# Gated linear recurrence layer, then delta-rule attention layer, with normalised output

A Trainium2 kernel in Tile, and a series of changes to it. Each change is traced through the code, then its result is given.

The kernel runs a two-layer trunk over 2048 tokens of width 1024, in two units of 1024 tokens cut into 512-column chunks. Each call of `products` makes a float32 projection from three products of high and low halves, 24 matmuls into one PSUM tile of tag `mm`. Generators spawned on `Weave` emit the instructions: a modelled clock for each engine and two kinds of wait, `Event` and `Slots`, decide the order in which the code writes them. After the first n, a `Slots` request for a tag with n buffers is granted only once the token n places earlier has been put back. Tile then places the tiles and adds the semaphores between engines.

## The inputs

The reference program's inputs, by name, type and shape:

~~~text
x: float32 [1, 2048, 1024]
c: float32 [1, 1024]
ada_w: float32 [2, 1024, 3072]
ada_b: float32 [2, 3072]
norm_g: float32 [2, 1024]
final_g: float32 [1024]
lru_in_w: float32 [1, 1024, 2048]
lru_conv_w: float32 [1, 4, 1024]
lru_conv_b: float32 [1, 1024]
lru_gate_w: float32 [1, 2, 8, 128, 128]
lru_gate_b: float32 [1, 2, 1024]
lru_lambda: float32 [1, 1024]
lru_out_w: float32 [1, 1024, 1024]
gdn_in_w: float32 [1, 1024, 4112]
gdn_conv_w: float32 [1, 4, 3072]
gdn_a_log: float32 [1, 8]
gdn_dt_bias: float32 [1, 8]
gdn_onorm_g: float32 [1, 128]
gdn_out_w: float32 [1, 1024, 1024]
~~~

## The kernel

This version passes the check below. Parts that the changes do not touch are left out, as marked.

~~~python
from contextlib import ExitStack
import concourse.bass as bass
import concourse.tile as tile
from concourse import mybir
from concourse._compat import with_exitstack
from concourse.masks import make_identity
F32 = mybir.dt.float32
F32R = mybir.dt.float32r
BF16 = mybir.dt.bfloat16
AF = mybir.ActivationFunctionType
ALU = mybir.AluOpType
S = 2048
D = 1024
P = 128
KT = D // P
T = 1024
NU = S // T
TC = 512
NTC = T // TC
TB = TC // P
NB = T // P
NH = 8
ZS = ((1, 1, 1, 1, 1, 0, 0, 3), (1, 1, 1, 1, 1, 0, 0, 3))
AHEAD = 8
KINDS = "kvq"
TP = 5
TURN = 2
BLK = 2
KTN, QTN = 6, 4
EPS = 1e-6
class Event:
    t = None
    value = None
class Slots:
    def __init__(self, n):
        self.n, self.taken, self.freed = n, 0, {}
class Hold:
    def __init__(self, weave, slots, token, n):
        self.weave, self.slots, self.token, self.n = weave, slots, token, n
    def done(self):
        self.n -= 1
        if self.n == 0:
            self.weave.put(self.slots, self.token)
class Thread:
    def __init__(self, gen, prio, t):
        self.gen, self.prio, self.t, self.want = gen, prio, t, None
class Weave:
    SEEN = 0.92
    LAG = {"pe": 0.23, "act": 0.3, "dve": 0.3, "pool": 0.25}
    def __init__(self):
        self.free = dict.fromkeys(("pe", "act", "dve", "pool", "sp", "dma"), 0.0)
        self.threads = []
        self.now = 0.0
    def spawn(self, gen, prio, delay=0.0):
        th = Thread(gen, prio, self.now + delay)
        self.threads.append(th)
        self.advance(th, None)
    def advance(self, th, value):
        self.now = th.t
        try:
            th.want = th.gen.send(value)
        except StopIteration:
            self.threads.remove(th)
    def put(self, slots, token):
        slots.freed[token] = self.now
    def set(self, event, value=True):
        event.t, event.value = self.now, value
    def start(self, th):
        w = th.want
        if isinstance(w, Event):
            return None if w.t is None else max(th.t, w.t)
        if isinstance(w, Slots):
            last = w.taken - w.n
            if last < 0:
                return th.t
            return max(th.t, w.freed[last]) if last in w.freed else None
        return max(th.t, self.free.get(w[0], 0.0))
# ... lines 78 to 103 left out
def trunk_kernel(ctx, tc, x, c, ada_w, ada_b, ada_c, norm_c, final_g, w1, cw1, cb1, gate_w, gate_b, lam, ow1,
# ... lines 105 to 107 left out
    PSUM = bass.MemoryType.PSUM
    dram = ctx.enter_context(tc.tile_pool(name="dram", bufs=1, space=bass.MemoryType.DRAM))
    cp = ctx.enter_context(tc.tile_pool(name="cp", bufs=1))
    hp = ctx.enter_context(tc.tile_pool(name="hp", bufs=1))
    xp = ctx.enter_context(tc.tile_pool(name="xp", bufs=2))
    ps = ctx.enter_context(tc.tile_pool(name="ps", bufs=2, space=PSUM))
    pools = {}
    y_d = dram.tile([D, S], F32, name="y_d")
    x1_d = dram.tile([S, D], F32, name="x1_d")
    z_d = dram.tile([D, S], F32, name="z_d")
    o_d = dram.tile([S // P, P, KT, 4, 32], F32, name="o_d")
    gate_d = dram.tile([1, D], F32, name="gate_d")
    def f(ap):
        return ap.bitcast(F32)
    def flat(ap):
        return ap.rearrange("p a b -> p (a b)")
    ident = cp.tile([P, P], F32, name="ident")
    make_identity(nc, ident)
    ones = cp.tile([P, P], F32, name="ones")
    pool.memset(ones, 1.0)
    mhalf = cp.tile([P, 16], F32, name="mhalf")
    pool.memset(mhalf, -0.5)
    upper = cp.tile([P, P], F32, name="upper")
# ... lines 131 to 133 left out
    lstrict = cp.tile([P, P], F32R, name="lstrict")
    with tc.tile_pool(name="tri", bufs=1) as tri:
        low = tri.tile([P, P], F32, name="low")
# ... lines 137 to 140 left out
    fold = cp.tile([32, 32], F32, name="fold")
    pool.memset(fold, 0.0)
    pool.tensor_tensor(fold[:, 0:16], ident[0:32, 0:16], ident[0:32, 16:32], ALU.add)
    c_col = cp.tile([P, KT], F32, name="c_col")
    cond = cp.tile([P, 2, 2, KT], F32, name="cond")
    sp2 = cp.tile([P, KT], F32, name="sp2")
    sp4n = cp.tile([P, KT], F32, name="sp4n")
    aexp = cp.tile([P, NH], F32, name="aexp")
    cw1_s = cp.tile([P, KT, 4], F32, name="cw1_s")
    cb1_s = cp.tile([P, KT], F32, name="cb1_s")
    gb_s = cp.tile([P, 2, KT], F32, name="gb_s")
    cw2_s = cp.tile([P, 24, 4], F32, name="cw2_s")
    onorm_s = cp.tile([P, 1], F32, name="onorm_s")
    dtb_s = cp.tile([P, NH], F32, name="dtb_s")
    carry1 = cp.tile([P, KT, 4], F32, name="carry1")
    hcar = cp.tile([P, KT], F32, name="hcar")
    carry2 = cp.tile([P, 24, 4], F32, name="carry2")
    states = [cp.tile([P, P], F32, name=f"state{h}") for h in range(NH)]
    tags = {"hf": ("xp", 2), "b4": ("xp", 4), "tt": ("xp", 2), "raw": ("xp", 2), "whi": ("xp", 2), "wlo": ("xp", 2),
            "ss": ("xp", 4), "rs": ("xp", 4)}
    tags |= {f"tf{n}": ("l1", 1) for n in range(6)}
    tags |= {t: ("ps", 2) for t in ("mm", "tp", "c", "d")}
    tags |= {t: ("l1", n) for t, n in {"xe1": 2, "xf1": 2, "tg": 4, "th": 2, "tz": 2, "gw": 1, "gh": 1, "gl": 1, "ada": 1, "ng": 1}.items()}
    tags |= {"yf": ("o1", 1), "yh": ("o1", 2), "yl": ("o1", 2), "xr": ("o1", 2), "g1": ("o1", 1)}
    tags |= {t: ("l2", n) for t, n in {
        "xe": 2, "xf": 2, "kt": KTN, "qt": QTN, "vt": 2, "ec": 2, "eh": 1, "el": 1, "ac": 4, "atn": 4, "kd": 4, "vn": 4,
        "rq": 4, "nk": 4, "oo": 2, "tblk": 1, "ttmp": 1, "tf": 2, "zt": 2, "t2": 2, "yt": 2, "so": 2, "ro": 2,
        "ssk": 2, "ssq": 2, "rk": 2, "cc": 2, "junk": 1, "ab": 1, "gin": 1, "gg": 1, "spe": 1, "spd": 1, "beta": 2,
        "gs": 2, "eg": 2}.items()}
    for t in ("xe", "xf", "vt", "ec", "eh", "el", "ab", "gin", "gg", "spe", "spd"):
        tags[t] = ("l2a", tags[t][1])
    tags |= {"g2": ("o2a", 1), "fg": ("o2a", 1), "xta": ("o2a", 2)}
    tags |= {"oh": ("o2", 3), "ol": ("o2", 3), "xt": ("o2", 4), "ot": ("o2", 2)}
    slots = {t: Slots(n) for t, (_, n) in tags.items()}
    slots["turn"] = Slots(TURN)
    pools.update(xp=xp, ps=ps)
    phase, early = ExitStack(), ExitStack()
    def enter(*names):
        for name in names:
            if name.endswith("a"):
                pools[name] = early.enter_context(tc.tile_pool(name=name, bufs=1, side="right"))
            else:
                pools[name] = phase.enter_context(tc.tile_pool(name=name, bufs=1))
    def tile_(shape, tag, name, dtype=F32):
        p, n = tags[tag]
        return pools[p].tile(shape, dtype, tag=tag, name=name, bufs=n)
    w = Weave()
    events = {}
    def ev(*key):
        return events.setdefault(key, Event())
    def put(tag, token):
        w.put(slots[tag], token)
    STT, EV, CP, TR, MM, M4 = 0.665, 0.605, 0.48, 0.109, 0.2163, 0.218
    KB = 1024
    def rsqrt(out, ssq, mul, n):
        pool.tensor_scalar(ssq, ssq, mul, EPS, ALU.mult, ALU.add)
        pool.tensor_tensor(out, ssq, mhalf[:, 0:n], ALU.pow)
    def softplus(out, src, e, d):
# ... lines 199 to 211 left out
        dve.scalar_tensor_tensor(out, src, 0.0, m, ALU.max, ALU.add)
    def finish_columns(layer, part, d, src):
        sl = slice(4 * d, 4 * d + 4)
        cl = cond[:, layer, part, sl]
        yield "dve", 0.08, 0.13
        dve.tensor_tensor(cl, src, ada_s[:, layer, part, sl], ALU.add)
        if part == 1:
            yield "dve", 0.08
            dve.scalar_tensor_tensor(cl, cl, 1.0, norm_s[:, layer, sl], ALU.add, ALU.mult)
        w.set(ev("cond", layer, part, d))
    def columns_of(acc, pt):
        for q in range(4):
            pe.matmul(pt[:, q:q + 1], lhsT=acc[:, q * P:(q + 1) * P], rhs=ones[:, 0:1], start=True, stop=True)
    FIRST = ((1, 0), (0, 0), (1, 1), (0, 1))
    def first_loads_thread():
        yield ev("small")
        for n, (part, d) in enumerate(FIRST):
# ... lines 229 to 231 left out
            raw = p.tile([P, KT, TC], F32, tag=f"h{'hl'[n % 2]}{'BC'[n // 2]}", name=f"ada{n}")
# ... lines 233 to 238 left out
    def arrive_thread(event, value=True):
        yield "none", w.free["dma"] + w.SEEN - w.now
        w.set(event, value)
# ... lines 242 to 258 left out
    def first_pe_thread():
        c_bc, ttok = yield ev("cbc")
        for n in (0, 2):
            raw = yield ev("adaraw", n)
            ctok = yield slots["c"]
            pt = ps.tile([P, TC], F32, tag="c", name="adaps")
# ... lines 265 to 280 left out
    def first_dve_thread():
        yield ev("c")
        for n in (1, 3):
# ... lines 284 to 295 left out
            pt = ps.tile([P, 4], F32, tag="c", name="adac")
# ... lines 297 to 326 left out
    def row_halves_thread(parts):
        row = tile_([P, D], "g1", "gate0")
        yield ev("gw", 0, 2)
        for layer, part, d in parts:
# ... lines 331 to 347 left out
            pt = ps.tile([P, TC], F32, tag="tp", name="adapt")
# ... lines 349 to 373 left out
        w.set(ev("gates"))
    def scale_thread(xt, done):
        stok = yield slots["ss"]
        rtok = yield slots["rs"]
# ... lines 378 to 391 left out
    def half_tiles(key, slot):
        p = pools["hc"] if slot == "C" else hp
        hh, hl = (p.tile([P, KT, TC], F32R, tag=f"h{q}{slot}", name=f"h{q}_{key[0]}") for q in "hl")
        w.set(ev("tiles", key), (hh, hl))
        return hh, hl
    def norm_thread(key, layer, src, t0, slot, before, after, xtags=("b4",) * TB, htag="hf"):
# ... lines 398 to 413 left out
        for k in range(KT):
# ... lines 415 to 417 left out
            pt = ps.tile([P, TC], F32, tag=bank, name="tph")
# ... lines 419 to 423 left out
        for _, tag, tok in xts:
            put(tag, tok)
    def turn_thread(key, t_d, xt, tok, ttok, b):
        yield from scale_thread(xt, ev("scaled", key, b))
        for d in range(2):
# ... lines 429 to 441 left out
    def turned_thread(key, layer, src, t0, slot, before, between, after):
        for e in before:
            yield e
        t_d = dram.tile([KT, P, TC], F32, tag="xt_d", name="xt_d", bufs=2)
# ... lines 446 to 464 left out
    def reload_thread(key, t_d):
        for k in range(KT // 2):
            tok = yield slots["b4"]
            yield "sp", 512 * KB, False
            xk = tile_([P, 2, TC], "b4", "xk")
            sp.dma_start(out=xk, in_=t_d[2 * k:2 * k + 2].rearrange("k p t -> p k t"))
            w.spawn(arrive_thread(ev("xk", key, k), (xk, Hold(w, slots["b4"], tok, 2))), 0)
        w.set(ev("loaded", key))
    def later(gen):
        yield "none", w.free["dma"] + w.SEEN - w.now
        yield from gen
    def split_thread(layer, pt, release_, hh, hl, k, done, tag):
        for part in (1, 0):
            yield ev("cond", layer, part, k // 4)
# ... lines 479 to 498 left out
    def pair(a, b):
        return [(p, i) for i in range(NTC) for p in (a, b)]
# ... lines 501 to 514 left out
    def panel_load(name, p):
        layer, kind, h = p
        n = ("xz" if layer == 1 else "qkvz").index(kind) * KT + h
        rtok = yield slots["raw"]
        yield "sp", 512 * KB, False
        raw = tile_([P, KT, P], "raw", f"raw{n}")
        sp.dma_start(out=raw, in_=(w1 if layer == 1 else w2)[n])
        w.spawn(arrive_thread(ev("raw", name, p)), 0)
        return raw, rtok
    def panels_thread():
        yield ev("adaissue", 2)
        ahead = []
        for name, panels, _ in plans:
            for m, p in enumerate(panels):
                if m == 2 and name == ("in2", 0):
                    yield ev("owt", 1, 1)
                    yield ev("gates")
                if m == 0 and name == ("in1", 0):
                    for q in panels[0:2]:
                        ahead.append((yield from panel_load(name, q)))
                    w.set(ev("firstpanels"))
                if m in (2, len(panels) - 1) or m < 2 and name != ("in1", 0):
                    if name == ("in1", 0):
                        yield ev("adaissue", 3)
                    ahead.append((yield from panel_load(name, p)))
                htok = yield slots["whi"]
                ltok = yield slots["wlo"]
                if not ahead:
                    ahead.append((yield from panel_load(name, p)))
                raw, rtok = ahead.pop(0)
                yield ev("raw", name, p)
                yield "act", 0.95
                hi = tile_([P, KT, P], "whi", "whi", F32R)
                act.copy(hi, raw)
                yield "pool", 2.3
                lo = tile_([P, KT, P], "wlo", "wlo", F32R)
                pool.tensor_tensor(lo, raw, f(hi), ALU.subtract)
                put("raw", rtok)
                w.set(ev("w", name, p), (hi, lo, htok, ltok))
    def products(pt, lhs, rhs, wait=None):
        for k in range(KT):
            if wait is not None:
                yield wait(k)
            for n, (a, b) in enumerate(((0, 0), (0, 1), (1, 0))):
                yield "pe", MM, 0.0
                pe.matmul(pt, lhsT=lhs[a][:, k, :], rhs=rhs[b][:, k, :], start=(k == 0 and n == 0),
                          stop=(k == KT - 1 and n == 2))
    def job(name, jobs, n):
        u = name[1]
        p, i = jobs[n]
        layer, kind, m = p
        hi, lo, htok, ltok = yield ev("w", name, p)
        h = yield ev("tiles", (name, i))
        if layer == 2 and kind != "z":
            rtok = yield slots[kind + "t"]
        mtok = yield slots["mm"]
        pt = ps.tile([P, TC], F32, tag="mm", name="mm")
        yield from products(pt, (hi, lo), h, (lambda k: ev("split", (name, i), k)))
        if all(q != p for q, _ in jobs[n + 1:]):
            put("whi", htok)
            put("wlo", ltok)
        if layer == 1:
            w.spawn((conv1_thread if kind == "x" else z1_thread)(u, m, i, pt, mtok), 2, 0.2)
        elif kind == "z":
            w.spawn(zgate_thread(u, m, i, pt, mtok), 6, 0.2)
        else:
            w.spawn(conv2_thread(u, kind, m, i, pt, mtok, rtok), 5, 0.2)
        if all(j != i for _, j in jobs[n + 1:]):
            w.set(ev("free", name, i))
        w.set(ev("job", name, n))
    def project_thread():
        for name, panels, jobs in plans:
            if name == ("out1",):
                yield from out1_jobs()
                continue
            for n in range(len(jobs)):
                if name == ("in1", 0) and n < 2:
                    w.spawn(job(name, jobs, n), 8 + n)
                    if n == 1:
                        yield ev("job", name, 0)
                        yield ev("job", name, 1)
                else:
                    yield from job(name, jobs, n)
        yield from out2_jobs()
    def taps(xe, xf, wc):
        for j in range(1, 4):
            yield "dve", STT, 0.13 if j < 3 else 0.27
            dve.scalar_tensor_tensor(xf, xe[:, 1 + j:1 + j + TC], wc[:, j:j + 1], xf, ALU.mult, ALU.add)
    def extend(xe, pt, mtok, carry, key, g):
        if g == 0:
            yield "pool", 0.1
            pool.memset(xe[:, 0:4], 0.0)
        else:
            yield ev("carry", key, g - 1)
            yield "pool", 0.14
            pool.tensor_copy(out=xe[:, 0:4], in_=carry)
        yield "act", CP
        act.copy(xe[:, 4:4 + TC], pt)
        put("mm", mtok)
        yield "pool", 0.14, 0.0
        pool.tensor_copy(out=carry, in_=xe[:, TC:TC + 4])
        w.set(ev("carry", key, g))
    def conv1_thread(u, n, i, pt, mtok):
        etok = yield slots["xe1"]
        xe = tile_([P, TC + 4], "xe1", "xe1")
        yield ev("columns")
        yield from extend(xe, pt, mtok, carry1[:, n, :], ("x", n), u * NTC + i)
        ftok = yield slots["xf1"]
        yield "pool", 0.76
        xf = tile_([P, TC], "xf1", "xf1")
        pool.tensor_scalar(xf, xe[:, 1:1 + TC], cw1_s[:, n, 0:1], cb1_s[:, n:n + 1], ALU.mult, ALU.add)
        yield from taps(xe, xf, cw1_s[:, n, :])
        put("xe1", etok)
        w.set(ev("xf", u, n, i), (xf, ftok))
    def z1_thread(u, n, i, pt, mtok):
        ztok = yield slots["tz"]
        yield "act", CP
        tz = tile_([P, TC], "tz", "tz")
        act.activation(tz, pt, AF.Tanh, scale=0.5)
        yield "dve", EV
        dve.scalar_tensor_tensor(tz, tz, 1.0, pt, ALU.add, ALU.mult)
        put("mm", mtok)
        w.set(ev("tz", u, n, i), (tz, ztok))
    def gates_thread(u, n, i):
        xf, ftok = yield ev("xf", u, n, i)
        gh, gl = yield ev("gw", u, n)
        etok = yield slots["xe1"]
        ltok = yield slots["xr"]
        yield "act", CP
        xh = tile_([P, TC], "xe1", "xh", F32R)
        act.copy(xh, xf)
        yield "dve", EV
        xl = tile_([P, TC], "xr", "xl", F32R)
        dve.tensor_tensor(xl, xf, f(xh), ALU.subtract)
        for g in range(2):
            ctok = yield slots["c"]
            yield "pe", 3 * MM
            pg = ps.tile([P, TC], F32, tag="c", name="pg")
            for q, (a, b) in enumerate(((gh, xh), (gh, xl), (gl, xh))):
# ... lines 654 to 656 left out
        put("xr", ltok)
        w.set(ev("gated", u, n, i))
        tr, rtok = yield ev("gate1", u, n, i, 0)
        ti, itok = yield ev("gate1", u, n, i, 1)
        htok = yield slots["th"]
        yield "act", 0.71, 0.0
        th = tile_([P, TC], "th", "th")
        act.activation(th, tr, AF.Tanh, bias=sp2[:, n:n + 1], scale=sp2[:, n:n + 1])
        yield "act", 0.71
        act.activation(tr, tr, AF.Exp, bias=sp4n[:, n:n + 1], scale=sp4n[:, n:n + 1])
# ... lines 667 to 698 left out
    def gate_thread(u, n, i, g, pg, ctok):
        tok = yield slots["tg"]
        yield "act", 0.6
        tg = tile_([P, TC], "tg", "tg")
        act.activation(tg, pg, AF.Tanh, bias=gb_s[:, g, n:n + 1], scale=0.5)
        put("c", ctok)
        w.set(ev("gate1", u, n, i, g), (tg, tok))
# ... lines 706 to 728 left out
    def out_weights_thread(key, src, d, scale, slot, before, after):
# ... lines 730 to 732 left out
        hi, lo = (p.tile([P, KT, TC], F32R, tag=f"h{q}{slot}", name=f"o{q}_{key}") for q in "hl")
# ... lines 734 to 743 left out
        w.set(ev("owt", key, d), (hi, lo))
    def out_split_thread(key, d, k, raw, rtok, scale, hi, lo, after):
        for e in after:
            yield e
        yield "act", 0.95
        act.activation(hi[:, k:k + 2, :], raw, AF.Copy, scale=scale)
        yield "dve", 1.2
        dve.scalar_tensor_tensor(lo[:, k:k + 2, :], raw, scale, f(hi[:, k:k + 2, :]), ALU.mult, ALU.subtract)
        put("raw", rtok)
        w.set(ev("ow", key, d, k))
# ... lines 754 to 772 left out
    def out1_jobs():
        nb = S // P
        jobs = [(b + q, d) for b in range(0, nb, 2) for d in range(2) for q in range(2)]
        for b, d in jobs:
# ... lines 777 to 779 left out
            pt = ps.tile([P, TC], F32, tag="mm", name="mmo")
            yield from products(pt, (yh, yl), ow, (lambda k: ev("ow", 1, d, k // 2 * 2)))
            if d == 1:
                put("yh", htok)
                put("yl", ltok)
            w.spawn(residual1_thread(b, d, pt, mtok), 3, 0.2)
            if b == nb - 1:
                w.set(ev("free", "out1", d))
    def residual1_thread(b, d, pt, mtok):
        xr, xtok = yield ev("xr", b, d)
        row = yield ev("gate", 0, d)
        yield "dve", EV
        dve.tensor_tensor(pt, pt, row[:, d * TC:(d + 1) * TC], ALU.mult)
        yield "dve", EV
        dve.tensor_tensor(xr, pt, xr, ALU.add)
        put("mm", mtok)
        yield "sp", 256 * KB
        sp.dma_start(out=x1_d[b * P:(b + 1) * P, d * TC:(d + 1) * TC], in_=xr)
        put("xr", xtok)
        w.set(ev("x1", b, d))
    def xr_thread():
        for i in range(NTC):
            yield ev("gated", NU - 1, KT - 1, i)
        nb = S // P
        for b, d in [(b + q, d) for b in range(0, nb, 2) for d in range(2) for q in range(2)]:
            xtok = yield slots["xr"]
            yield "sp", 256 * KB
            xr = tile_([P, TC], "xr", "xr")
            sp.dma_start(out=xr, in_=x[b * P:(b + 1) * P, d * TC:(d + 1) * TC])
            w.set(ev("xr", b, d), (xr, xtok))
    def phase1_end_thread():
        for b in range(S // P):
            for d in range(2):
                yield ev("x1", b, d)
        phase.close()
        enter("l2", "l2a")
        w.set(ev("l2"))
    def conv2_thread(u, kind, h, i, pt, mtok, rtok):
        yield ev("l2")
        idx = "qkv".index(kind) * NH + h
        etok = yield slots["xe"]
        xe = tile_([P, TC + 4], "xe", "xe")
        yield from extend(xe, pt, mtok, carry2[:, idx, :], (kind, h), u * NTC + i)
        ftok = yield slots["xf"]
        yield "pool", 0.68
        xf = tile_([P, TC], "xf", "xf")
        pool.tensor_scalar(xf, xe[:, 1:1 + TC], cw2_s[:, idx, 0:1], 0.0, ALU.mult, ALU.add)
        yield from taps(xe, xf, cw2_s[:, idx, :])
        put("xe", etok)
        ttok = yield slots["tt"]
        yield "act", 0.53
        tt = tile_([P, TC], "tt", "tt")
        act.activation(tt, xf, AF.Tanh)
        yield "dve", EV
        r = tile_([P, TC], kind + "t", kind + "t")
        dve.scalar_tensor_tensor(r, tt, 1.0, xf, ALU.add, ALU.mult)
        put("xf", ftok)
        put("tt", ttok)
        w.set(ev(kind, u, h, i), (r, rtok))
    def zgate_thread(u, h, i, pt, mtok):
        ttok = yield slots["tt"]
        yield "act", CP
        tz = tile_([P, TC], "tt", "tz")
        act.activation(tz, pt, AF.Tanh, scale=0.5)
        yield "dve", EV
        dve.scalar_tensor_tensor(tz, tz, 1.0, pt, ALU.add, ALU.mult)
        put("mm", mtok)
        yield "sp", 256 * KB
        sp.dma_start(out=z_d[h * P:(h + 1) * P, u * T + i * TC:u * T + (i + 1) * TC], in_=tz)
        put("tt", ttok)
        w.set(ev("zd", u, h, i))
    def decay_thread(u):
        yield ev("tiles", (("in2", u), 0))
        ttok = yield slots["tt"]
        yield "sp", 64 * KB
        wraw = tile_([P, KT, 16], "tt", "wabr")
# ... lines 856 to 864 left out
        for i in range(NTC):
# ... lines 866 to 869 left out
            pab = ps.tile([32, TC], F32, tag="c", name="pab")
# ... lines 871 to 882 left out
            pb = ps.tile([P, TB, 32], F32, tag="tp", name="pb")
# ... lines 884 to 907 left out
        pgc = ps.tile([P, 2, NB * NH], F32, tag="tp", name="pgc")
# ... lines 909 to 915 left out
    def key_thread(u, h, i):
# ... lines 917 to 920 left out
        pd = ps.tile([P, TB, P], F32, tag="c", name="pd")
# ... lines 922 to 939 left out
        pk = ps.tile([P, TB, P], F32, tag="tp", name="pk")
# ... lines 941 to 971 left out
        pkk = ps.tile([P, TB, P], F32, tag="tp", name="pkk")
# ... lines 973 to 981 left out
        if i == 0:
            blk_d = dram.tile([NB * 4, 32, 32], F32, tag="blk_d", name="blk_d", bufs=2)
# ... lines 984 to 1020 left out
    def tokens_of(ap, name):
        htok = yield slots["hf"]
        yield "dve", EV
        tb = tile_([P, TB * 4, 32], "hf", "tb")
        dve.transpose(out=tb, in_=ap.rearrange("p (a i) -> p a i", i=32))
        t_d = dram.tile([TB, P, P], F32, tag=name, name=name, bufs=4)
        dst = t_d.rearrange("b (c j) (r i) -> r j (b c) i", j=32, i=32)
        for r in range(4):
            yield "sp", 64 * KB, r == 3
            sp.dma_start(out=dst[r], in_=tb[32 * r:32 * r + 32])
        put("hf", htok)
        return t_d
# ... lines 1033 to 1046 left out
    def query_thread(u, h, i):
# ... lines 1048 to 1050 left out
        pqk = ps.tile([P, TB, P], F32, tag="tp", name="pqk")
# ... lines 1052 to 1064 left out
    def inverses_thread(u, h):
# ... lines 1066 to 1094 left out
        tt_d = dram.tile([NB * 4, 32, 32], F32, tag="tt_d", name="tt_d", bufs=2)
# ... lines 1096 to 1100 left out
    def levels_thread(u, h):
        tt_d = yield ev("tt", u, h)
        acs = []
        for i in range(NTC):
            acs.append((yield ev("key", u, h, i))[2])
            for b in range(4):
                yield "sp", 16 * KB, i == NTC - 1 and b == 3
                q0 = b * NB + i * TB
                sp.dma_start(out=acs[i][32 * b:32 * b + 32, :, 32 * b:32 * b + 32],
                             in_=tt_d[q0:q0 + TB].rearrange("c j i -> j c i"))
        chunks = [(i, b, acs[i][:, b, :]) for i in range(NTC) for b in range(TB)]
        ftok = yield slots["tf"]
        yield "pool", 0.2
        tf = tile_([P, NTC, TB, 64], "tf", "tf")
        pool.memset(tf[0:32, :, :, 32:64], 0.0)
        for b in range(3):
            for i in range(NTC):
                yield "dve", 0.2, 0.0 if b < 2 or i == 0 else 0.27
                o = 32 * (b % 2)
                dve.transpose(out=tf[32 * b:32 * b + 32, i, :, o:o + 32],
                              in_=acs[i][32 * b:32 * b + 32, :, 32 * b:32 * b + 32])
        ctok = yield slots["c"]
        yield "pe", 0.56
        px = ps.tile([P, NTC, TB, 32], F32, tag="c", name="px")
        for a in (0, 64):
            for i, b, ac in chunks:
                pe.matmul(px[a + 32:a + 64, i, b, :], lhsT=ac[a:a + 32, a + 32:a + 64],
                          rhs=tf[a:a + 32, i, b, 0:32], start=True, stop=True)
        yield "act", 0.33, 0.0
        act.activation(tf[32:64, :, :, 0:32], px[32:64], AF.Copy, scale=-1.0)
        yield "dve", 0.33
        dve.tensor_scalar(tf[96:128, :, :, 0:32], px[96:128], -1.0, None, ALU.mult)
        put("c", ctok)
        ctok = yield slots["c"]
        yield "pe", 1.0
        pr = ps.tile([P, 2, NTC, TB, 32], F32, tag="c", name="pr")
        for a in (0, 64):
            for i, b, ac in chunks:
                pe.matmul(pr[a:a + 32, 0, i, b, :], lhsT=tf[a + 32:a + 64, i, b, 0:32],
                          rhs=ac[a + 32:a + 64, a + 32:a + 64], start=True, stop=True)
                if a == 0:
                    pe.matmul(pr[32:64, 1, i, b, :], lhsT=ac[32:64, 32:64], rhs=tf[32:64, i, b, 0:32],
                              start=True, stop=True)
        yield "act", 0.26, 0.0
        act.copy(tf[32:64, :, :, 0:32], pr[32:64, 1])
        yield "act", 0.2, 0.0
        act.copy(acs[0][64:96, :, 96:128], pr[64:96, 0, 0])
        for i, a in ((0, 0), (1, 0), (1, 64)):
            yield "dve", 0.2, 0.27 if a else 0.0
            dve.tensor_copy(out=acs[i][a:a + 32, :, a + 32:a + 64], in_=pr[a:a + 32, 0, i])
        put("c", ctok)
        ctok = yield slots["c"]
        yield "pe", 0.54
        px = ps.tile([P, NTC, TB, 64], F32, tag="c", name="px2")
        for i, b, ac in chunks:
            pe.matmul(px[64:128, i, b, :], lhsT=ac[0:64, 64:128], rhs=tf[0:64, i, b, :], start=True, stop=True)
        yield "act", 0.33, 0.0
        act.activation(tf[64:128, 0], px[64:128, 0], AF.Copy, scale=-1.0)
        yield "dve", 0.33
        dve.tensor_scalar(tf[64:128, 1], px[64:128, 1], -1.0, None, ALU.mult)
        put("c", ctok)
        ctok = yield slots["c"]
        yield "pe", 1.0
        pr = ps.tile([P, NTC, TB, 64], F32, tag="c", name="pr2")
        for i, b, ac in chunks:
            pe.matmul(pr[0:64, i, b, :], lhsT=tf[64:128, i, b, :], rhs=ac[64:128, 64:128], start=True, stop=True)
        put("tf", ftok)
        yield "dve", 0.33
        dve.tensor_copy(out=acs[0][0:64, :, 64:128], in_=pr[0:64, 0])
# ... lines 1170 to 1174 left out
    def release(tokens, *tags):
        for tag in tags:
            put(tag, tokens[tag])
    def recurrence_thread(u, h):
        beta, gs, eg = yield ev("dec", u)
        S_ = states[h]
        if u > 0:
            yield ev("state", u - 1, h)
        for i in range(NTC):
            yield ev("inv", u, h, i)
            kt, qt, rm, at, kd, vn, toks = yield ev("parts", u, h, i)
            otok = yield slots["oo"]
            sotok = yield slots["so"]
            oo = tile_([P, TB, P], "oo", "oo")
            so = tile_([P, TB], "so", "so")
            w.spawn(outputs_thread(u, h, i, oo, otok, so, sotok), 4)
            for b in range(TB):
                m = i * TB + b
                first, last = u + m == 0, u == NU - 1 and m == NB - 1
                kc, qc = kt[:, b * P:(b + 1) * P], qt[:, b * P:(b + 1) * P]
                if first:
                    pp = hold = None
                    zt = vn[:, b, :]
                else:
                    ptok = yield slots["d"]
                    yield "pe", 2 * M4
                    pp = ps.tile([P, 2, P], F32, tag="d", name="pp")
                    pe.matmul(pp[:, 0, :], lhsT=kc, rhs=S_, start=True, stop=True)
                    pe.matmul(pp[:, 1, :], lhsT=qc, rhs=S_, start=True, stop=True)
                    hold = Hold(w, slots["d"], ptok, 2)
                if b == TB - 1:
                    release(toks, "kt", "qt")
                w.spawn(output_thread(u, h, m, pp, hold, oo[:, b, :], so[:, b:b + 1], eg), 1)
                if not first:
                    ztok = yield slots["zt"]
                    yield "dve", 0.27
                    zt = tile_([P, P], "zt", "zt")
                    dve.scalar_tensor_tensor(zt, pp[:, 0, :], eg[:, 0, m, h:h + 1], vn[:, b, :], ALU.mult,
                                             ALU.subtract)
                    hold.done()
                ptok = yield slots["d"]
                yield "pe", M4
                py = ps.tile([P, P], F32, tag="d", name="py")
                pe.matmul(py, lhsT=rm[:, b, :], rhs=zt, start=True, stop=True)
                if not first:
                    put("zt", ztok)
                ytok = yield slots["yt"]
                yield "act", 0.16
                yt = tile_([P, P], "yt", "yt")
                act.activation(yt, py, AF.Copy, scale=1.0 if first else -1.0)
                put("d", ptok)
                ptok = yield slots["d"]
                yield "pe", M4 if last else 2 * M4
                pS = ps.tile([P, 2, P], F32, tag="d", name="pS")
                if not last:
                    pe.matmul(pS[:, 0, :], lhsT=kd[:, b, :], rhs=yt, start=True, stop=True)
                pe.matmul(pS[:, 1, :], lhsT=at[:, b, :], rhs=yt, start=True, stop=True)
                put("yt", ytok)
                hold = Hold(w, slots["d"], ptok, 1 if last else 2)
                w.set(ev("pS", u, h, m), (pS, hold))
                if b == TB - 1:
                    release(toks, "ac", "vn", "kd", "atn")
                if last:
                    return
# ... lines 1239 to 1244 left out
        w.set(ev("state", u, h))
    def output_thread(u, h, m, pp, hold, o, so, eg):
        if pp is None:
            pS, hold = yield ev("pS", u, h, m)
            yield "dve", 0.2
            dve.tensor_copy(out=o, in_=pS[:, 1, :])
            hold.done()
        else:
            ttok = yield slots["t2"]
            yield "act", 0.26
            t2 = tile_([P, P], "t2", "t2")
            act.activation(t2, pp[:, 1, :], AF.Copy, scale=eg[:, 0, m, h:h + 1])
            hold.done()
            pS, hold = yield ev("pS", u, h, m)
            yield "dve", 0.2
            dve.tensor_tensor(o, pS[:, 1, :], t2, ALU.add)
            hold.done()
            put("t2", ttok)
        rq = (yield ev("rq", u, h, m // TB))[0]
        yield "act", 0.4
        junk = tile_([P, P], "junk", "junko", BF16)
        act.activation(junk, o, AF.Square, scale=rq[:, m % TB:m % TB + 1], accum_out=so)
        w.set(ev("o", u, h, m))
    def outputs_thread(u, h, i, oo, otok, so, sotok):
        for b in range(TB):
            yield ev("o", u, h, i * TB + b)
# ... lines 1271 to 1310 left out
    def queries_end_thread():
        for i in range(NTC):
            yield ev("parts", NU - 1, NH - 1, i)
            yield ev("rq", NU - 1, NH - 1, i)
        early.close()
        enter("o2a")
        w.set(ev("o2a"))
    def phase2_end_thread():
        for h in range(NH):
            for i in range(NTC):
                yield ev("oput", h, i)
        phase.close()
        enter("o2")
        w.set(ev("o2"))
# ... lines 1325 to 1341 left out
    def gated_thread(b, on, tok, zs, ztok):
# ... lines 1343 to 1350 left out
        yield "act", 0.95
        yh = tile_([P, KT, P], htag, "oh", F32R)
        act.copy(yh, zs)
        yield "dve", 1.14
        yl = tile_([P, KT, P], ltag, "ol", F32R)
        dve.tensor_tensor(yl, zs, f(yh), ALU.subtract)
        put("b4", ztok)
        w.set(ev("ohl", b), (yh, yl, (htag, htok), (ltag, ltok)))
    def xt_thread():
        for b in range(S // P):
            tag = "xta" if b < AHEAD else "xt"
            yield ev("o2a" if b < AHEAD else "o2")
            if b == 2:
                yield ev("owissue", 2, 1)
            tok = yield slots[tag]
            yield "sp", 512 * KB
            xt = tile_([P, D], tag, "xt2")
            sp.dma_start(out=xt, in_=x1_d[b * P:(b + 1) * P, :])
            w.set(ev("xt", b), (xt, tag, tok))
    def out2_jobs():
        nb = S // P
        jobs = [(0, 0), (1, 0), (0, 1), (1, 1)] + [(b, d) for b in range(2, nb) for d in range(2)]
        for b, d in jobs:
            yh, yl, htok, ltok = yield ev("ohl", b)
            ow = yield ev("owtiles", 2, d)
            mtok = yield slots["mm"]
            pt = ps.tile([P, TC], F32, tag="mm", name="mmo")
            yield from products(pt, (yh, yl), ow, (lambda k: ev("ow", 2, d, k // 2 * 2)))
            if d == 1:
                put(*htok)
                put(*ltok)
            w.spawn(final_thread(b, d, pt, mtok), 3, 0.2)
    def final_thread(b, d, pt, mtok):
        xt, tag, tok = yield ev("xt", b)
        row = yield ev("row", "g2")
        yield "dve", EV
        dve.tensor_tensor(pt, pt, row[:, d * TC:(d + 1) * TC], ALU.mult)
        yield "dve", EV
        dve.tensor_tensor(xt[:, d * TC:(d + 1) * TC], pt, xt[:, d * TC:(d + 1) * TC], ALU.add)
        put("mm", mtok)
        w.set(ev("res", b, d))
        if d == 0:
            return
        yield ev("res", b, 0)
        otag = "raw" if b < AHEAD else "ot"
        otok = yield slots[otag]
        stok = yield slots["ss"]
        yield "act", 1.04
        ot = tile_([P, D], otag, "ot")
        ss = tile_([P, 1], "ss", "ss")
        act.activation(ot, xt, AF.Square, accum_out=ss)
        rtok = yield slots["rs"]
        yield "pool", 0.75
        rs = tile_([P, 1], "rs", "rs")
        rsqrt(rs, ss, 1.0 / D, 1)
        put("ss", stok)
        fg = yield ev("row", "fg")
        yield "dve", 1.2
        dve.scalar_tensor_tensor(ot, xt, rs, fg, ALU.mult, ALU.mult)
        put("rs", rtok)
        put(tag, tok)
        yield "sp", 512 * KB
        sp.dma_start(out=out[b * P:(b + 1) * P, :], in_=ot)
        put(otag, otok)
    def rows_thread():
        yield ev("o2a")
        for name, src in (("g2", gate_d), ("fg", final_g)):
            yield "sp", 512 * KB
            row = tile_([P, D], name, name)
            sp.dma_start(out=row, in_=src.to_broadcast([P, D]))
            w.set(ev("row", name), row)
            yield ev("owissue", 2, 1)
    with tc.manual_schedule():
        enter("hc", "o1", "l1")
        ada_s = tile_([P, 2, 2, KT], "ada", "ada_s")
        norm_s = tile_([P, 2, KT], "ng", "norm_s")
        in1, in2 = [("in1", u) for u in range(NU)], [("in2", u) for u in range(NU)]
        w.spawn(first_small_thread(), 0)
        w.spawn(norm_thread((in1[0], 0), 0, x, 0, "A", [], [], htag="tg"), 1)
# ... lines 1430 to 1471 left out
_ORDER = ["x", "c", "ada_w", "ada_b", "ada_c", "norm_c", "final_g", "w1", "cw1", "cb1", "gate_w", "gate_b", "lam", "ow1",
# ... lines 1473 to 1476 left out
    def panels(w):
        return w.reshape(KT, P, w.shape[1] // P, P).transpose(2, 1, 0, 3)
    def cols(a):
        return a.reshape(a.shape[:-1] + (-1, P)).transpose((a.ndim,) + tuple(range(a.ndim)))
# ... lines 1481 to 1505 left out
def build(nc, arrays):
    args = [nc.dram_tensor(f"in_{n}", a.shape, mybir.dt.from_np(a.dtype), kind="ExternalInput").ap()
            for n, a in arrays.items()]
    args.append(nc.dram_tensor("out_0", (S, D), F32, kind="ExternalOutput").ap())
    with tile.TileContext(nc) as tc:
        trunk_kernel(tc, *args)
def kernel(**inputs):
    import concourse.bacc as bacc
    from concourse.bass_utils import run_bass_kernel_spmd
    arrays = layout(**inputs)
    nc = bacc.Bacc("TRN2", target_bir_lowering=False, num_devices=1)
    build(nc, arrays)
    r = run_bass_kernel_spmd(nc, [{f"in_{n}": a for n, a in arrays.items()}], core_ids=[0])
    return r.results[0]["out_0"].reshape(1, S, D)
~~~

## The check

Each version is built for the chip and then run in the instruction-level simulator with its race detector on. The run must end, and the outputs must be finite and agree with the reference within bounds. A version can fail by a data race (a PSUM bank conflict among them), a semaphore race, a deadlock, NaN or inf, wrong values, a read of memory that it has not written, or a refusal by the build. The simulator fills memory that was never written with NaN and refuses most reads of bytes that still belong to an earlier tile. Tile gives a tile its slot at its first write; tiles of one tag take their slots in the order in which the code first writes them, while other ready work may be reordered; a deadlock over slots is found when the kernel is built.

## Change 1, to the kernel above

This one passes the check and is taken as given; some later changes start from it.

~~~diff
--- before.py
+++ after.py
@@ -22,11 +22,12 @@
 NH = 8
 ZS = ((1, 1, 1, 1, 1, 0, 0, 3), (1, 1, 1, 1, 1, 0, 0, 3))
 AHEAD = 8
+POOLED = ""
 KINDS = "kvq"
 TP = 5
 TURN = 2
 BLK = 2
-KTN, QTN = 6, 4
+KTN, QTN = 6, 5
 EPS = 1e-6
 class Event:
     t = None
@@ -46,7 +47,7 @@
         self.gen, self.prio, self.t, self.want = gen, prio, t, None
 class Weave:
     SEEN = 0.92
-    LAG = {"pe": 0.23, "act": 0.3, "dve": 0.3, "pool": 0.25}
+    LAG = {"pe": 0.2, "act": 0.3, "dve": 0.3, "pool": 0.2}
     def __init__(self):
         self.free = dict.fromkeys(("pe", "act", "dve", "pool", "sp", "dma"), 0.0)
         self.threads = []
@@ -163,7 +164,7 @@
     tags |= {t: ("l1", n) for t, n in {"xe1": 2, "xf1": 2, "tg": 4, "th": 2, "tz": 2, "gw": 1, "gh": 1, "gl": 1, "ada": 1, "ng": 1}.items()}
     tags |= {"yf": ("o1", 1), "yh": ("o1", 2), "yl": ("o1", 2), "xr": ("o1", 2), "g1": ("o1", 1)}
     tags |= {t: ("l2", n) for t, n in {
-        "xe": 2, "xf": 2, "kt": KTN, "qt": QTN, "vt": 2, "ec": 2, "eh": 1, "el": 1, "ac": 4, "atn": 4, "kd": 4, "vn": 4,
+        "xe": 2, "xf": 2, "kt": KTN, "qt": QTN, "vt": 1, "ec": 2, "eh": 1, "el": 1, "ac": 4, "atn": 4, "kd": 4, "vn": 4,
         "rq": 4, "nk": 4, "oo": 2, "tblk": 1, "ttmp": 1, "tf": 2, "zt": 2, "t2": 2, "yt": 2, "so": 2, "ro": 2,
         "ssk": 2, "ssq": 2, "rk": 2, "cc": 2, "junk": 1, "ab": 1, "gin": 1, "gg": 1, "spe": 1, "spd": 1, "beta": 2,
         "gs": 2, "eg": 2}.items()}
@@ -565,7 +566,8 @@
         layer, kind, m = p
         hi, lo, htok, ltok = yield ev("w", name, p)
         h = yield ev("tiles", (name, i))
-        if layer == 2 and kind != "z":
+        rtok = None
+        if layer == 2 and kind in "kq":
             rtok = yield slots[kind + "t"]
         mtok = yield slots["mm"]
         pt = ps.tile([P, TC], F32, tag="mm", name="mm")
@@ -596,8 +598,8 @@
                 else:
                     yield from job(name, jobs, n)
         yield from out2_jobs()
-    def taps(xe, xf, wc):
-        for j in range(1, 4):
+    def taps(xe, xf, wc, j0=1):
+        for j in range(j0, 4):
             yield "dve", STT, 0.13 if j < 3 else 0.27
             dve.scalar_tensor_tensor(xf, xe[:, 1 + j:1 + j + TC], wc[:, j:j + 1], xf, ALU.mult, ALU.add)
     def extend(xe, pt, mtok, carry, key, g):
@@ -640,6 +642,8 @@
         gh, gl = yield ev("gw", u, n)
         etok = yield slots["xe1"]
         ltok = yield slots["xr"]
+        if (u, n, i) == (NU - 1, KT - 1, NTC - 1):
+            w.set(ev("lasthalves"))
         yield "act", CP
         xh = tile_([P, TC], "xe1", "xh", F32R)
         act.copy(xh, xf)
@@ -798,8 +802,7 @@
         put("xr", xtok)
         w.set(ev("x1", b, d))
     def xr_thread():
-        for i in range(NTC):
-            yield ev("gated", NU - 1, KT - 1, i)
+        yield ev("lasthalves")
         nb = S // P
         for b, d in [(b + q, d) for b in range(0, nb, 2) for d in range(2) for q in range(2)]:
             xtok = yield slots["xr"]
@@ -824,12 +827,20 @@
         yield "pool", 0.68
         xf = tile_([P, TC], "xf", "xf")
         pool.tensor_scalar(xf, xe[:, 1:1 + TC], cw2_s[:, idx, 0:1], 0.0, ALU.mult, ALU.add)
-        yield from taps(xe, xf, cw2_s[:, idx, :])
+        ttok = yield slots["tt"]
+        if kind in POOLED:
+            yield "act", CP
+            tt = tile_([P, TC], "tt", "t1")
+            act.activation(tt, xe[:, 2:2 + TC], AF.Copy, scale=cw2_s[:, idx, 1:2])
+            yield "pool", 1.23
+            pool.tensor_tensor(xf, xf, tt, ALU.add)
+        yield from taps(xe, xf, cw2_s[:, idx, :], 2 if kind in POOLED else 1)
         put("xe", etok)
-        ttok = yield slots["tt"]
         yield "act", 0.53
         tt = tile_([P, TC], "tt", "tt")
         act.activation(tt, xf, AF.Tanh)
+        if kind == "v":
+            rtok = yield slots["vt"]
         yield "dve", EV
         r = tile_([P, TC], kind + "t", kind + "t")
         dve.scalar_tensor_tensor(r, tt, 1.0, xf, ALU.add, ALU.mult)
@@ -1150,7 +1161,7 @@
             dve.tensor_copy(out=acs[i][a:a + 32, :, a + 32:a + 64], in_=pr[a:a + 32, 0, i])
         put("c", ctok)
         ctok = yield slots["c"]
-        yield "pe", 0.54
+        yield "pe", 0.4
         px = ps.tile([P, NTC, TB, 64], F32, tag="c", name="px2")
         for i, b, ac in chunks:
             pe.matmul(px[64:128, i, b, :], lhsT=ac[0:64, 64:128], rhs=tf[0:64, i, b, :], start=True, stop=True)
@@ -1160,7 +1171,7 @@
         dve.tensor_scalar(tf[64:128, 1], px[64:128, 1], -1.0, None, ALU.mult)
         put("c", ctok)
         ctok = yield slots["c"]
-        yield "pe", 1.0
+        yield "pe", 0.9
         pr = ps.tile([P, NTC, TB, 64], F32, tag="c", name="pr2")
         for i, b, ac in chunks:
             pe.matmul(pr[0:64, i, b, :], lhsT=tf[64:128, i, b, :], rhs=ac[64:128, 64:128], start=True, stop=True)
@@ -1204,7 +1215,6 @@
                     hold = Hold(w, slots["d"], ptok, 2)
                 if b == TB - 1:
                     release(toks, "kt", "qt")
-                w.spawn(output_thread(u, h, m, pp, hold, oo[:, b, :], so[:, b:b + 1], eg), 1)
                 if not first:
                     ztok = yield slots["zt"]
                     yield "dve", 0.27
@@ -1212,6 +1222,7 @@
                     dve.scalar_tensor_tensor(zt, pp[:, 0, :], eg[:, 0, m, h:h + 1], vn[:, b, :], ALU.mult,
                                              ALU.subtract)
                     hold.done()
+                w.spawn(output_thread(u, h, m, pp, hold, oo[:, b, :], so[:, b:b + 1], eg), 1)
                 ptok = yield slots["d"]
                 yield "pe", M4
                 py = ps.tile([P, P], F32, tag="d", name="py")
~~~

## Change 2, on top of change 1

~~~diff
--- before.py
+++ after.py
@@ -552,12 +552,12 @@
                 pool.tensor_tensor(lo, raw, f(hi), ALU.subtract)
                 put("raw", rtok)
                 w.set(ev("w", name, p), (hi, lo, htok, ltok))
-    def products(pt, lhs, rhs, wait=None):
+    def products(pt, lhs, rhs, wait=None, dur=MM):
         for k in range(KT):
             if wait is not None:
                 yield wait(k)
             for n, (a, b) in enumerate(((0, 0), (0, 1), (1, 0))):
-                yield "pe", MM, 0.0
+                yield "pe", dur, 0.0
                 pe.matmul(pt, lhsT=lhs[a][:, k, :], rhs=rhs[b][:, k, :], start=(k == 0 and n == 0),
                           stop=(k == KT - 1 and n == 2))
     def job(name, jobs, n):
@@ -839,8 +839,6 @@
         yield "act", 0.53
         tt = tile_([P, TC], "tt", "tt")
         act.activation(tt, xf, AF.Tanh)
-        if kind == "v":
-            rtok = yield slots["vt"]
         yield "dve", EV
         r = tile_([P, TC], kind + "t", kind + "t")
         dve.scalar_tensor_tensor(r, tt, 1.0, xf, ALU.add, ALU.mult)
@@ -1380,48 +1378,73 @@
             w.set(ev("xt", b), (xt, tag, tok))
     def out2_jobs():
         nb = S // P
-        jobs = [(0, 0), (1, 0), (0, 1), (1, 1)] + [(b, d) for b in range(2, nb) for d in range(2)]
-        for b, d in jobs:
+        parts = {b: [(0, TC), (TC, TC)] for b in range(nb - 1)} | {nb - 1: [(0, TC), (TC, TC // 2), (TC + TC // 2, TC // 2)]}
+        jobs = [(0, 0), (1, 0), (0, 1), (1, 1)] + [(b, q) for b in range(2, nb) for q in range(len(parts[b]))]
+        for b, q in jobs:
+            c0, n = parts[b][q]
+            d, o = divmod(c0, TC)
             yh, yl, htok, ltok = yield ev("ohl", b)
             ow = yield ev("owtiles", 2, d)
+            if q == 0:
+                w.spawn(finish_thread(b, len(parts[b])), 3, 3.0)
             mtok = yield slots["mm"]
-            pt = ps.tile([P, TC], F32, tag="mm", name="mmo")
-            yield from products(pt, (yh, yl), ow, (lambda k: ev("ow", 2, d, k // 2 * 2)))
-            if d == 1:
+            pt = ps.tile([P, n], F32, tag="mm", name="mmo")
+            yield from products(pt, (yh, yl), [t[:, :, o:o + n] for t in ow],
+                                (lambda k: ev("ow", 2, d, k // 2 * 2)), MM * n / TC)
+            if q == len(parts[b]) - 1:
                 put(*htok)
                 put(*ltok)
-            w.spawn(final_thread(b, d, pt, mtok), 3, 0.2)
-    def final_thread(b, d, pt, mtok):
+            w.spawn(final_thread(b, q, c0, n, pt, mtok), 3, 0.2)
+    def final_thread(b, q, c0, n, pt, mtok):
+        xt = (yield ev("xt", b))[0]
+        row = yield ev("row", "g2")
+        sl = slice(c0, c0 + n)
+        dur = 0.065 + 0.54 * n / TC
+        yield "dve", dur
+        dve.tensor_tensor(pt, pt, row[:, sl], ALU.mult)
+        yield "dve", dur
+        dve.tensor_tensor(xt[:, sl], pt, xt[:, sl], ALU.add)
+        put("mm", mtok)
+        ot, ss = yield ev("ot", b)
+        yield "act", 0.1 + 0.43 * n / TC
+        act.activation(ot[:, sl], xt[:, sl], AF.Square, accum_out=ss[:, q:q + 1])
+        w.set(ev("sq", b, q))
+    def finish_thread(b, parts):
         xt, tag, tok = yield ev("xt", b)
-        row = yield ev("row", "g2")
-        yield "dve", EV
-        dve.tensor_tensor(pt, pt, row[:, d * TC:(d + 1) * TC], ALU.mult)
-        yield "dve", EV
-        dve.tensor_tensor(xt[:, d * TC:(d + 1) * TC], pt, xt[:, d * TC:(d + 1) * TC], ALU.add)
-        put("mm", mtok)
-        w.set(ev("res", b, d))
-        if d == 0:
-            return
-        yield ev("res", b, 0)
         otag = "raw" if b < AHEAD else "ot"
         otok = yield slots[otag]
         stok = yield slots["ss"]
-        yield "act", 1.04
         ot = tile_([P, D], otag, "ot")
-        ss = tile_([P, 1], "ss", "ss")
-        act.activation(ot, xt, AF.Square, accum_out=ss)
+        ss = tile_([P, 4], "ss", "ss4")
+        w.set(ev("ot", b), (ot, ss))
+        fg = yield ev("row", "fg")
+        yield ev("sq", b, 0)
+        if parts > 2:
+            yield "dve", 0.6
+            dve.tensor_tensor(xt[:, 0:TC], xt[:, 0:TC], fg[:, 0:TC], ALU.mult)
+        for q in range(1, parts):
+            yield ev("sq", b, q)
+            yield "pool", 0.1
+            pool.tensor_tensor(ss[:, 0:1], ss[:, 0:1], ss[:, q:q + 1], ALU.add)
         rtok = yield slots["rs"]
         yield "pool", 0.75
         rs = tile_([P, 1], "rs", "rs")
-        rsqrt(rs, ss, 1.0 / D, 1)
+        rsqrt(rs, ss[:, 0:1], 1.0 / D, 1)
         put("ss", stok)
-        fg = yield ev("row", "fg")
-        yield "dve", 1.2
-        dve.scalar_tensor_tensor(ot, xt, rs, fg, ALU.mult, ALU.mult)
+        if parts > 2:
+            yield "act", 0.53, 0.0
+            act.activation(ot[:, 0:TC], xt[:, 0:TC], AF.Copy, scale=rs)
+            yield "dve", 0.665
+            dve.scalar_tensor_tensor(ot[:, TC:D], xt[:, TC:D], rs, fg[:, TC:D], ALU.mult, ALU.mult)
+        else:
+            yield "dve", 1.2
+            dve.scalar_tensor_tensor(ot, xt, rs, fg, ALU.mult, ALU.mult)
         put("rs", rtok)
         put(tag, tok)
-        yield "sp", 512 * KB
-        sp.dma_start(out=out[b * P:(b + 1) * P, :], in_=ot)
+        step = TC if parts > 2 else D
+        for c0 in range(0, D, step):
+            yield "sp", step // 2 * KB, c0 == D - step
+            sp.dma_start(out=out[b * P:(b + 1) * P, c0:c0 + step], in_=ot[:, c0:c0 + step])
         put(otag, otok)
     def rows_thread():
         yield ev("o2a")
~~~

The change removes the `vt` slot request from `conv2_thread`, and divides the final stage between `final_thread` and `finish_thread`, cutting the last block into three column parts. Two things are to be checked: whether each `vt` tile's first write is emitted after the last reads of the previous `vt` tile, and whether `xt[:, 0:TC]` is multiplied by `fg` only after its squares are summed into `ss`.

`tags` gives `vt` one buffer in `l2a`, and 2 × 8 × 2 = 32 `v` tiles pass through it. `job` requests a `kind + "t"` slot only for `kind in "kq"`, and the deleted `rtok = yield slots["vt"]` was the request that covered `v`. Before `dve.scalar_tensor_tensor(r, tt, 1.0, xf, ALU.add, ALU.mult)` a thread now waits only for `l2`, the previous chunk's carry, its own `xe`, `xf` and `tt` slots, and the engines.

The lines that pass a `v` tile on are left out; the printed way to token order is `dve.transpose` in `tokens_of`, and it first waits for one of two `hf` slots. No printed line holds the next `vt` write behind it, so that write can be emitted first. It then needs the single slot; the slot needs the earlier tile's transpose; the transpose stands behind the write on the vector queue, which the Trainium skill's PSUM page calls strict FIFO. The circle is closed.

In `finish_thread` the `fg` product follows `yield ev("sq", b, 0)`, set after the Square with `accum_out`, so that place holds. The build stops on `vt`.

Verdict: it deadlocks.

Result: the version deadlocked.

~~~text
DeadlockException: Deadlock detected!
Tile vt_10204 (needed by I-10205, InstTensorScalarPtr from kernel.py::844) is waiting for a slot of tag 'vt' (without tag= or offset=, a tile's tag is its name) of pool 'l2a' (bufs=1); all of that tag's slots are held by vt_10196.
If the tiles on a line above must be live at the same time, raise bufs= for their tag or give some of them another tag.
  line 1551, in kernel: build(nc, arrays)
  line 1544, in build: with tile.TileContext(nc) as tc:
~~~

## Change 3, on top of change 1

~~~diff
--- before.py
+++ after.py
@@ -552,12 +552,12 @@
                 pool.tensor_tensor(lo, raw, f(hi), ALU.subtract)
                 put("raw", rtok)
                 w.set(ev("w", name, p), (hi, lo, htok, ltok))
-    def products(pt, lhs, rhs, wait=None):
+    def products(pt, lhs, rhs, wait=None, dur=MM):
         for k in range(KT):
             if wait is not None:
                 yield wait(k)
             for n, (a, b) in enumerate(((0, 0), (0, 1), (1, 0))):
-                yield "pe", MM, 0.0
+                yield "pe", dur, 0.0
                 pe.matmul(pt, lhsT=lhs[a][:, k, :], rhs=rhs[b][:, k, :], start=(k == 0 and n == 0),
                           stop=(k == KT - 1 and n == 2))
     def job(name, jobs, n):
@@ -1131,7 +1131,7 @@
                 dve.transpose(out=tf[32 * b:32 * b + 32, i, :, o:o + 32],
                               in_=acs[i][32 * b:32 * b + 32, :, 32 * b:32 * b + 32])
         ctok = yield slots["c"]
-        yield "pe", 0.56
+        yield "pe", 0.38
         px = ps.tile([P, NTC, TB, 32], F32, tag="c", name="px")
         for a in (0, 64):
             for i, b, ac in chunks:
@@ -1143,7 +1143,7 @@
         dve.tensor_scalar(tf[96:128, :, :, 0:32], px[96:128], -1.0, None, ALU.mult)
         put("c", ctok)
         ctok = yield slots["c"]
-        yield "pe", 1.0
+        yield "pe", 0.88
         pr = ps.tile([P, 2, NTC, TB, 32], F32, tag="c", name="pr")
         for a in (0, 64):
             for i, b, ac in chunks:
~~~

The change gives `products` a `dur` parameter with default `MM`, and lowers the modelled PE times of the first two matmul groups in `levels_thread`. Two things are to be checked: whether every call of `products` still issues the same matmuls with the same `start` and `stop` flags, and whether the resulting instruction order still writes each `c` tile only after the slot's earlier readers are issued.

`MM` is bound to 0.2163 above `products`, so the default `dur=MM` is that number. The printed calls in `job`, `out1_jobs` and `out2_jobs` pass four arguments and leave `dur` alone. The loop still emits 8 × 3 = 24 matmuls, with `start` at `k == 0 and n == 0` and `stop` at `k == KT - 1 and n == 2`. The operands and flags are those of the version it starts from.

`c` has two slots, and `levels_thread` takes a token before each of `px`, `pr`, `px2` and `pr2`. The first `put("c", ctok)` follows the `act.activation` and `dve.tensor_scalar` that read `px`; the second follows two `act.copy` and three `dve.tensor_copy` of `pr`.

The new 0.38 and 0.88 enter only the modelled PE time. `Slots` grants a request when token `w.taken - w.n` is in `freed`, whatever the clock says, and `put` records it after those readers are emitted. No request or `put` is edited, so each `c` write still follows its slot's earlier readers.

Verdict: it passes the check.

Result: the version passed the check.

## Change 4, on top of change 3

~~~diff
--- before.py
+++ after.py
@@ -552,12 +552,12 @@
                 pool.tensor_tensor(lo, raw, f(hi), ALU.subtract)
                 put("raw", rtok)
                 w.set(ev("w", name, p), (hi, lo, htok, ltok))
-    def products(pt, lhs, rhs, wait=None, dur=MM):
+    def products(pt, lhs, rhs, wait=None):
         for k in range(KT):
             if wait is not None:
                 yield wait(k)
             for n, (a, b) in enumerate(((0, 0), (0, 1), (1, 0))):
-                yield "pe", dur, 0.0
+                yield "pe", MM, 0.0
                 pe.matmul(pt, lhsT=lhs[a][:, k, :], rhs=rhs[b][:, k, :], start=(k == 0 and n == 0),
                           stop=(k == KT - 1 and n == 2))
     def job(name, jobs, n):
@@ -827,20 +827,12 @@
         yield "pool", 0.68
         xf = tile_([P, TC], "xf", "xf")
         pool.tensor_scalar(xf, xe[:, 1:1 + TC], cw2_s[:, idx, 0:1], 0.0, ALU.mult, ALU.add)
+        yield from taps(xe, xf, cw2_s[:, idx, :])
+        put("xe", etok)
         ttok = yield slots["tt"]
-        if kind in POOLED:
-            yield "act", CP
-            tt = tile_([P, TC], "tt", "t1")
-            act.activation(tt, xe[:, 2:2 + TC], AF.Copy, scale=cw2_s[:, idx, 1:2])
-            yield "pool", 1.23
-            pool.tensor_tensor(xf, xf, tt, ALU.add)
-        yield from taps(xe, xf, cw2_s[:, idx, :], 2 if kind in POOLED else 1)
-        put("xe", etok)
         yield "act", 0.53
         tt = tile_([P, TC], "tt", "tt")
         act.activation(tt, xf, AF.Tanh)
-        if kind == "v":
-            rtok = yield slots["vt"]
         yield "dve", EV
         r = tile_([P, TC], kind + "t", kind + "t")
         dve.scalar_tensor_tensor(r, tt, 1.0, xf, ALU.add, ALU.mult)
~~~

The change removes the `dur` parameter of `products` and the `POOLED` branch of `conv2_thread`, takes the `tt` slot after the taps, and drops the `vt` slot request. Two things are to be checked: whether `tt` tiles are first written in the order in which their slots are taken, and whether each `vt` tile's first write is emitted after the last reads of the previous `vt` tile.

`tt` has two slots. `ttok = yield slots["tt"]` now stands after `put("xe", etok)`, with only the ACT wait between it and the tanh that first writes the tile; `zgate_thread` has the same shape. A token is granted once the token two places earlier is back, so two tiles at most are outstanding for two buffers and either write order fits. The removed `POOLED` branch tested membership in an empty string. That place holds.

`vt` has one buffer, and 2 × 8 × 2 = 32 tiles pass through it. `job` requests `kind + "t"` slots for `kind in "kq"` only, and the request in `conv2_thread` is gone. The write of `r` waits on its own `xf`, `tt` and DVE, while the previous tile's read, by the printed way to token order `dve.transpose` in `tokens_of`, waits for one of two `hf` slots.

The next `vt` write can therefore be emitted ahead of that transpose. The write then waits for the only slot, the slot for the transpose, and the transpose for the write ahead of it on the in-order vector queue. The stuck write also keeps its `xf` source occupied.

Verdict: it deadlocks.

Result: the version deadlocked.

~~~text
DeadlockException: Deadlock detected!
Tile vt_8335 (needed by I-8336, InstTensorScalarPtr from kernel.py::838) is waiting for a slot of tag 'vt' (without tag= or offset=, a tile's tag is its name) of pool 'l2a' (bufs=1); all of that tag's slots are held by vt_8271.
Tile xf_8420 (needed by I-8421, InstTensorScalarPtr from kernel.py::829) is waiting for a slot of tag 'xf' (without tag= or offset=, a tile's tag is its name) of pool 'l2a' (bufs=2); all of that tag's slots are held by xf_8227, xf_8299.
If the tiles on a line above must be live at the same time, raise bufs= for their tag or give some of them another tag.
  line 1520, in kernel: build(nc, arrays)
  line 1513, in build: with tile.TileContext(nc) as tc:
~~~
